# A change to a kernel

A Trainium2 kernel in raw Bass. Each change is traced through the code before it is run; then its result is given, and at the end why.

## The inputs

From the reference program:

~~~python
D_MODEL = 1024
BATCH = 1
SEQ = 512
DEPTH = 2
A_HEADS = 8
A_HEAD_DIM = 64
A_V_DIM = 2 * A_HEAD_DIM
A_WIDTH = A_HEADS * A_V_DIM
B_HEADS = 8
B_QK_DIM = 64
B_V_DIM = 128
B_WIDTH = B_HEADS * B_V_DIM
CONV_WIDTH = 4
CHUNK = 64
Q_BLOCK = 128
ROPE_THETA = 10000.0
EPS = 1e-6
NEG_INIT = -1e30
SPLITS = (
    A_HEADS * 2 * A_HEAD_DIM,
    A_HEADS * 2 * A_HEAD_DIM,
    A_WIDTH,
    A_WIDTH,
    2 * B_HEADS * B_QK_DIM,
    B_WIDTH,
    B_HEADS,
    B_HEADS,
    B_WIDTH,
    B_WIDTH,
    D_MODEL,
    D_MODEL,
)
D_IN = sum(SPLITS)
RET_HEADS = 4
RET_QK_DIM = 128
RET_V_DIM = 256
RET_CHUNK = 128
SB_HEADS = 8
SB_HEAD_DIM = 128
SB_BLOCK = 128
D_FF = 4 * D_MODEL
ROPE_BASE = 10000.0
NORM_EPS = 1e-6
GN_EPS = 1e-5
RET_QK = RET_HEADS * RET_QK_DIM
RET_V = RET_HEADS * RET_V_DIM
SB_W = SB_HEADS * SB_HEAD_DIM
IN_SIZES = (RET_QK, RET_QK, RET_V, RET_V, SB_W, SB_W, SB_W, D_MODEL, D_MODEL)
D_IN_2 = RET_QK * 2 + RET_V * 2 + SB_W * 3 + D_MODEL * 2
def setup_inputs(seed=0):
    out = dict(first_inputs(seed))
    for name, value in second_inputs(seed + 1).items():
        if name != "x":
            out[name + "_2"] = value
    return out
def setup_inputs(seed=0):
    import zlib
    import numpy as np
    out = dict(_drawn_inputs(seed))
    spreads = {}
    factors = {'q_norm_g': 6.205,
     'k_norm_g': 5.398,
     'attn_norm_g': 3.233,
     'conv_b': 5.672,
     'igate_b': 64.0,
     'mlstm_norm_g': 7.953,
     'g_mix_2': 2.984,
     'g_final_2': 7.397,
     'g_mlp_2': 3.921}
    for name, (base, spread) in spreads.items():
        noise = np.random.default_rng([zlib.crc32(name.encode()), seed]).standard_normal(out[name].shape)
        drawn = base * np.exp(spread * noise) if base else spread * noise
        out[name] = __import__('jax').numpy.asarray(drawn.astype(out[name].dtype))
    for name, factor in factors.items():
        out[name] = (out[name] * factor).astype(out[name].dtype)
    return out
~~~

## The kernel

This version passes the check below. Parts that the changes do not touch are left out, as marked.

~~~python
import math
from contextlib import ExitStack, contextmanager
import numpy as np
import concourse.bass as bass
from concourse import mybir
F32 = mybir.dt.float32
F32R = mybir.dt.float32r
BF16 = mybir.dt.bfloat16
I32 = mybir.dt.int32
ACT = mybir.ActivationFunctionType
ALU = mybir.AluOpType
AX_X = mybir.AxisListType.X
P = 128
D = 1024
S = 512
DEPTH = 2
KT = D // P
# ... lines 18 to 22 left out
B_HEADS, B_DK, B_DV = 8, 64, 128
# ... lines 24 to 30 left out
TRI = 1280
# ... lines 32 to 53 left out
def constant_arrays():
    c = np.zeros((P, CST), np.float32)
    i = np.arange(P)
    c[:, C_IDENT:C_IDENT + P] = np.eye(P)
    c[:, C_MQ:C_MQ + P] = np.where(i[None, :] <= i[:, None], 0.0, BIG_NEG)
    key_major = np.where(i[:, None] <= i[None, :], 0.0, BIG_NEG)
    c[:, C_MS:C_MS + TB * P] = np.tile(key_major, (1, TB))
    c[:, C_MX:C_MX + P] = np.where(i[None, :] < i[:, None], 0.0, BIG_NEG)
# ... lines 62 to 64 left out
    c[:, C_SGN] = np.where(i % 64 < 32, -1.0, 1.0)
    c[:, C_EPS] = EPS
    c[:, C_GEPS] = GN_EPS
    c[:, C_ONE] = 1.0
    inv = (10000.0 ** (-np.arange(64, dtype=np.float64) / 64)).astype(np.float32)
    ang = (np.arange(S, dtype=np.float32)[None, :] * inv[i % 64][:, None]).astype(np.float64)
    rot = np.stack([np.cos(ang), np.sin(ang) * np.where(i < 64, -1.0, 1.0)[:, None]], 1)
    gamma = 1.0 - 2.0 ** (-5.0 - np.arange(R_HEADS))
# ... lines 73 to 87 stand in the diff
    def __init__(self, eng):
        self.eng, self.terms, self.n = eng, [], {}
    @contextmanager
    def loop(self, turns, **per):
        with self.eng.Fori(0, turns) as reg:
# ... lines 93 to 100 left out
    def add(self, name, k=1):
        self.n[name] = self.n.get(name, 0) + k
        return k
    def at(self, name, more=0, div=1, times=1):
        v = (self.n.get(name, 0) + more) // div * times
        for reg, per in self.terms:
            k = per.get(name, 0)
            assert k % div == 0, (name, k, div)
            if k:
                v = reg * (k // div * times) + v
        return v
# ... lines 112 to 114 left out
PANELS_B = (B_HEADS // 2) * 8
# ... lines 116 to 122 left out
NORMS = 1 + DEPTH + 2 * DEPTH
PE_MISC_L1 = 51
PE_MISC_L2 = 22
ACT_L1 = 144
ACT_A = 9
# ... lines 128 to 134 stand in the diff
DVE_R = 31
class Region:
    def __init__(self, nc, start, end):
        self.nc, self.cursor, self.end = nc, start, end
    def put(self, name, shape, dt=F32):
        size = int(np.prod(shape[1:])) * (2 if dt == BF16 else 4)
        buf = self.nc.alloc_sbuf_tensor_at(name, shape, dt, offset=self.cursor)
        self.cursor += (size + 31) // 32 * 32
        assert self.cursor <= self.end, (name, self.cursor - self.end)
        return buf
class Memory:
    def __init__(self, nc, ctx):
# ... lines 147 to 156 left out
        place = Region(nc, o_x, o_h)
        self.x = place.put("x", [P, TB, D])
        place = Region(nc, o_h, o_a)
        self.h_hi = place.put("h_hi", kts, F32R)
        self.h_lo = place.put("h_lo", kts, F32R)
        place = Region(nc, o_a, o_b)
        self.a_hi = place.put("a_hi", kts, F32R)
        self.a_lo = place.put("a_lo", kts, F32R)
        place = Region(nc, o_b, o_w)
        self.b_hi = place.put("b_hi", kts, F32R)
        self.b_lo = place.put("b_lo", kts, F32R)
        place = Region(nc, o_w, o_u)
        self.raw = place.put("raw", kw)
        self.w_hi = place.put("w_hi", kw, F32R)
        place = Region(nc, o_w, o_u)
        self.w_lo = place.put("w_lo", kw, F32R)
        place = Region(nc, o_u, o_rest)
        self.u_hi = place.put("u_hi", kts, F32R)
        self.u_lo = place.put("u_lo", kts, F32R)
        place = Region(nc, o_rest, nc.sbuf_top)
# ... lines 177 to 179 left out
        self.ident_b = place.put("ident_b", [P, P], BF16)
        self.mq_b = place.put("mq_b", [P, P], BF16)
        self.mx_b = place.put("mx_b", [P, P], BF16)
        self.ms_b = place.put("ms_b", [P, TB * P], BF16)
        self.prm = place.put("prm", [P, 48])
        self.sm = place.put("sm", [P, 96])
        self.gcol = place.put("gcol", [P, B_HEADS, TB])
        self.ecol = place.put("ecol", [P, B_HEADS, TB])
        self.pcol = place.put("pcol", [P, 2, TB])
        end = place.cursor
        place = Region(nc, end, nc.sbuf_top)
        self.cos = place.put("cos", [P, S])
        self.sin = place.put("sin", [P, S])
# ... lines 193 to 203 stand in the diff
        place = Region(nc, at_cos, nc.sbuf_top)
        self.om = place.put("om", [P, TRI])
        self.stk_lo = place.put("stk_lo", [P, S], F32R)
        place = Region(nc, o_u + 2 * tile, o_rest)
        self.xn = place.put("xn", [P, TB, D])
        place = Region(nc, at_cos, nc.sbuf_top)
        self.g_row = place.put("g_row", [P, D])
        self.junk = place.put("junk", [P, 512])
        place = Region(nc, o_a, o_b)
# ... lines 213 to 221 left out
        place = Region(nc, o_b, o_w)
# ... lines 223 to 232 left out
        self.erow = place.put("erow", [8, S])
        self.zrow = place.put("zrow", [8, S])
        self.p0 = place.put("p0", [P, TRI])
        self.p1 = place.put("p1", [P, TRI])
        place = Region(nc, o_u, o_rest)
# ... lines 238 to 254 left out
        place = Region(nc, o_u, o_rest)
        self.yq = place.put("yq", [P, S])
        self.yk = place.put("yk", [P, S])
        self.sgq = place.put("sgq", [P, S])
        self.sgk = place.put("sgk", [P, S])
# ... lines 260 to 271 stand in the diff
        self.svT = place.put("svT", [P, S])
        self.sv_hi = place.put("sv_hi", [P, TB, S_DH], F32R)
        self.rq = place.put("rq", [P, S])
        self.rk = place.put("rk", [P, S])
        self.rrq = place.put("rrq", [P, S])
# ... lines 277 to 286 left out
        self.sw_hi = place.put("sw_hi", [P, TRI], F32R)
        self.sw_lo = place.put("sw_lo", [P, TRI], F32R)
        place = Region(nc, o_u + 4 * S * 4, o_rest)
        self.ro = place.put("ro", [P, TB, R_DV])
        place = Region(nc, o_u + 8 * S * 4, o_rest)
        self.left = place.put("left", [P, TRI])
        place = Region(nc, o_a, o_w)
        self.up_hi = place.put("up_hi", [P, 16, S], F32R)
        self.up_lo = place.put("up_lo", [P, 16, S], F32R)
        place = Region(nc, o_u, o_rest)
# ... lines 297 to 300 left out
        place = Region(nc, o_u, o_rest)
        self.yq_lo = place.put("yq_lo", [P, S], F32R)
        self.yk_lo = place.put("yk_lo", [P, S], F32R)
        self.yq_hi = place.put("yq_hi", [P, S], F32R)
        self.yk_hi = place.put("yk_hi", [P, S], F32R)
        place = Region(nc, o_u + 4 * S * 4, o_rest)
        self.rq_lo = place.put("rq_lo", [P, S], F32R)
# ... lines 308 to 329 stand in the diff
def program(nc, t, out):
# ... lines 331 to 336 stand in the diff
        acc_free = [s["acc_free0"], s["acc_free1"]]
        acc = [m.bank[0], m.bank[1]]
        misc = m.bank[7]
        st = [m.bank[2][:, 0:512], m.bank[3][:, 0:384], m.bank[4][:, 0:256], m.bank[3][:, 384:512]]
        zt = [m.bank[3][:, 384:512], m.bank[4][:, 0:256], m.bank[3][:, 0:384], m.bank[2][:, 0:512]]
        mst = [m.bank[4][:, 0:512], m.bank[5][:, 0:384], m.bank[6][:, 0:256], m.bank[5][:, 384:512]]
        sq = [[m.bank[4 + k][:, 384:512], m.bank[6][:, 256 * k:256 * k + 256], m.bank[4 + k][:, 0:384],
               m.bank[2 + k][:, 0:512]] for k in range(2)]
# ... lines 345 to 347 left out
        turn = [m.bank[2][:, 0:512], m.bank[4][:, 0:384], m.bank[6][:, 0:384]]
        pairs = ((1, 3), (3, 2), (2, 1), (0, 0))
        pv = m.bank[3]
        xb = [m.bank[2 + i] for i in range(TB)]
        turned = [[m.bank[6], m.bank[2]], [misc, m.bank[3]], [m.bank[6], m.bank[4]], [m.bank[3], m.bank[5]]]
        block = ctx.enter_context(nc.Block())
        @block.sync
        def _(sp):
            at = Place(sp)
            def panel(w, l, n):
                slot = at.slot(RING)
                sp.wait_ge(s["used"], at.at("panel", 1))
                sp.dma_start(m.raw[:, slot], t[w][bass.ds(l, 1), bass.ds(n, 1)].squeeze(0).squeeze(0)
# ... lines 361 to 426 left out
        def _(pool):
            at = Place(pool)
            def split_panel():
# ... lines 430 to 435 left out
                nc.gpsimd.tensor_tensor(m.w_lo[:, slot], m.raw[:, slot], m.w_hi[:, slot].bitcast(F32),
                                        ALU.subtract).then_inc(s["split"], 1)
# ... lines 438 to 442 left out
        def _(pe):
# ... lines 444 to 450 left out
            def gemm(x_hi, x_lo):
                slot = at.slot(RING)
                c = at.n.get("acc", 0) % 2
                pe.wait_ge(s["split"], at.at("panel", 1))
# ... lines 455 to 462 left out
            def first_panels():
# ... lines 464 to 473 left out
                pe.wait_ge(s["split"], at.at("panel", 1))
# ... lines 475 to 478 left out
                pe.wait_ge(s["split"], at.at("panel", 2))
# ... lines 480 to 487 left out
            def project(x_hi, x_lo, tiles, ready, before, last):
# ... lines 489 to 498 left out
                for q in range(count - held):
                    pe.wait_ge(s["split"], at.at("panel", q + 1))
# ... lines 501 to 506 left out
                for b in range(TB):
                    for q in range(count - held, count):
                        if b == 0:
                            pe.wait_ge(s["split"], at.at("panel", q + 1))
# ... lines 511 to 514 left out
                    if b < TB - 1:
                        mm.then_inc(s["xb_done"], 1)
# ... lines 517 to 552 left out
            def scores():
                pe.wait_ge(s["qk_ready"], at.at("a", 1, times=2))
                pe.wait_ge(s["on_ready"], at.at("a", 1))
# ... lines 556 to 569 left out
            def weight_turns(g):
                pe.wait_ge(s["a_ready"], at.at("a", times=TB) + (1, 2, 4)[g])
                start = QOFF[groups[g][0]]
                for qb in groups[g]:
                    for sb in range(qb + 1):
                        o = QOFF[qb] + sb * P
                        mm = nc.tensor.transpose(turn[g][:, o - start:o - start + P], m.p0[:, o:o + P], m.ident[:])
                mm.then_inc(s["turned"], 1)
            def values(g):
                if g == 0:
                    pe.wait_ge(s["v_ready"], at.at("a", 1))
                    pe.wait_ge(s["max_ready"], at.at("a", times=TB) + TB)
                pe.wait_ge(s["aT_ready"], at.at("a", times=len(groups)) + (g + 1))
                for qb in groups[g]:
                    for sb in range(qb + 1):
                        o = QOFF[qb] + sb * P
                        mm = nc.tensor.matmul(pv[:, qb * P:qb * P + P], m.p1[:, o:o + P], m.v[:, sb],
                                              start=sb == 0, stop=sb == qb)
                if g == len(groups) - 1:
                    mm.then_inc(s["pv_done"], 1)
            def output_turns():
                pe.wait_ge(s["on_ready"], at.at("a", 2))
                misc_bank()
                turn4(misc, lambda b: m.o_sb[:, b]).then_inc(s["oT_done"], 1)
            def h_gemm():
                gemm(m.h_hi, m.h_lo)
            def gate_rows():
                pe.wait_ge(s["wif_ready"], at.at("layer", 1))
# ... lines 598 to 601 left out
                mm.then_inc(s["gates_done"], 1)
            def row_turns():
                pe.wait_ge(s["rows_ready"], at.at("layer", 1))
                pe.wait_ge(s["erow_ready"], at.at("layer", 1))
                misc_bank()
                pe.sem_inc(s["pe_step"], 1)
                for i, row in enumerate((m.grow, m.erow)):
                    for b in range(TB):
# ... lines 610 to 623 stand in the diff
                r = slice(64 * a, 64 * a + 64)
                for sb in range(TB):
                    keys, tok = slice(sb * P, sb * P + P), slice(sb * P, S)
                    mm = product(mst[sb], m.yk_hi[r, keys], m.yk_lo[r, keys], m.yq_hi[r, tok], m.yq_lo[r, tok],
                                 True, True)
                mm.then_inc(s["bs_done"], 1)
            def m_value_turns(a):
                pe.wait_ge(s["bvT_ready"], at.at("pair", times=2) + (a + 1))
# ... lines 632 to 644 stand in the diff
                pe.wait_ge(s["bon_ready"], at.at("pair", times=2) + (a + 1))
                misc_bank()
                turn4(misc, lambda b: m.hs[:, b]).then_inc(s["boT_done"], 1)
            def z_scores(a):
                pe.wait_ge(s["sk_lo_ready"], at.at("r", times=2) + (a + 1))
                if a == 0:
                    pe.wait_ge(s["rw_ready"], at.at("r", 2))
                for qb in ZORDER:
# ... lines 653 to 655 left out
                    mm = nc.tensor.matmul(zt[qb][:, qb * P:n], m.ident_b[:], m.mx_b[:], start=False, stop=True,
# ... lines 657 to 663 left out
            def stick_turns(a):
                pe.wait_ge(s["w_ready"], at.at("r", times=2) + (a + 1))
                for sb in (0, 1, 3, 2):
                    for qb in range(sb, TB):
                        o = ZOFF[qb] + sb * P
                        mm = nc.tensor.transpose(st[sb][:, (qb - sb) * P:(qb - sb) * P + P], m.om[:, o:o + P],
                                                 m.ident[:])
                    if sb != 1:
                        mm.then_inc(s["wT_done"], 1)
            def s_values(a):
# ... lines 674 to 676 left out
                for sb in range(TB):
                    n = S - sb * P
                    w = slice(SOFF[sb], SOFF[sb] + n)
                    mm = product(m.bank[5][:, sb * P:S], m.sv_hi[:, sb], m.sv_lo[:, sb], m.sw_hi[:, w],
                                 m.sw_lo[:, w], sb == 0, sb == TB - 1)
# ... lines 682 to 686 left out
            def r_scores():
                pe.wait_ge(s["rqk_ready"], at.at("r", 1, times=2))
                pe.wait_ge(s["bank2_free"], at.at("r", 1))
                for sb in range(TB):
                    keys, tok = slice(sb * P, sb * P + P), slice(sb * P, S)
                    mm = product(st[sb], m.rk_hi[:, keys], m.rk_lo[:, keys], m.rq_hi[:, tok], m.rq_lo[:, tok],
# ... lines 693 to 704 left out
            def r_output_turns(half):
# ... lines 706 to 708 left out
                turn4((misc, m.bank[2])[half], lambda b: m.ro[:, b, half * P:half * P + P]).then_inc(s["roT_done"], 1)
# ... lines 710 to 727 left out
            with at.loop(DEPTH, panel=PANELS_L1, acc=PANELS_L1 - PANELS_D, xb=2, norm=1, layer=1, merge=1,
                         a=A_HEADS, pair=B_HEADS // 2, misc=PE_MISC_L1):
# ... lines 730 to 757 left out
                row_turns()
                output_turns()
                at.add("a")
                at.add("layer")
                with at.loop(B_HEADS // 2, panel=8, acc=8, pair=1, misc=4):
# ... lines 763 to 769 stand in the diff
                    m_scores(0)
                    m_value_turns(1)
# ... lines 772 to 778 stand in the diff
                    h_gemm()
                    m_output_turns(1)
                    at.add("pair")
                merge()
                project_merged()
# ... lines 784 to 835 left out
        def _(act):
            at = Place(act)
            activation = nc.scalar.activation
            def own(ins):
                ins.then_inc(s["act_step"], at.add("own"))
                act.wait_ge(s["act_step"], at.at("own"))
# ... lines 842 to 862 left out
            def inv_sqrt(dst, src, scale, eps, ready):
                own(activation(dst, src, ACT.Ln, bias=eps, scale=scale))
                activation(dst, dst, ACT.Exp, scale=-0.5).then_inc(ready, 1)
# ... lines 866 to 878 left out
            def norm(gain):
                act.wait_ge(s["x_done"], at.at("proj", times=KT) + 1)
                act.dma_start(m.g_row[:], gain.to_broadcast([P, D])).then_inc(s["gain_in"], 16)
# ... lines 882 to 899 left out
            def angles_out():
                for k, angles in enumerate((m.red, m.red2)):
                    act.wait_ge(s["angles_ready"], k + 1)
                    activation(m.trig[:, k], angles[:].rearrange("p (b f) -> p b f", b=TB).unsqueeze(2)
                               .to_broadcast([P, TB, 4, 32]), ACT.Sin).then_inc(s["trig_ready"], 1)
# ... lines 905 to 935 left out
            def lambda_exponents():
                act.wait_ge(s["lam_sum"], at.at("layer", 1))
                activation(m.sm[:, 10:12], m.sm[:, 8:10], ACT.Exp).then_inc(s["lam_exp"], 1)
# ... lines 939 to 947 left out
            def group_rstd(which, sq_buf, ahead):
                act.wait_ge(s["ss_done"], at.at("a", ahead, times=2) + (which + 1))
                if which == 1:
                    own(activation(sq_buf[:], misc[:], ACT.Ln, bias=m.col[:, 2:3], scale=1.0 / A_DH))
                    act.sem_inc(s["misc_free"], 1)
                    activation(sq_buf[:], sq_buf[:], ACT.Exp, scale=-0.5).then_inc(s["rstd_ready"], 1)
                else:
                    rows = m.sm[:, 84:92]
# ... lines 956 to 958 left out
                    activation(rows, rows, ACT.Copy, scale=-(A_DH ** -0.5)).then_inc(s["rstd_ready"], 1)
            def values_out(ahead):
# ... lines 961 to 963 left out
                act.sem_inc(s["v_ready"], 1)
            def exponentials():
                for j, qb in enumerate(order):
                    act.wait_ge(s["max_ready"], at.at("a", times=TB) + (j + 1))
                    w = slice(QOFF[qb], QOFF[qb] + (qb + 1) * P)
                    for k, p in enumerate((m.p0, m.p1)):
                        i = 2 * qb + k
                        ins = activation(p[:, w], p[:, w], ACT.Exp, bias=m.sm[:, 20 + i:21 + i], scale=-1.0,
                                         accum_out=m.sm[:, 28 + i:29 + i])
                    ins.then_inc(s["p_ready"], 1)
            def turned_out(g):
                act.wait_ge(s["turned"], at.at("a", times=len(groups)) + (g + 1))
                o = QOFF[groups[g][0]]
                activation(m.p1[:, o:o + turn[g].shape[-1]], turn[g], ACT.Copy).then_inc(s["aT_ready"], 1)
# ... lines 978 to 993 left out
            def gate_rows():
                act.wait_ge(s["gates_done"], at.at("layer", 1))
                own(activation(m.g16[:], misc[0:16, :], ACT.Identity, bias=m.prm[0:16, BIASES:BIASES + 1]))
                act.sem_inc(s["misc_free"], 1)
                act.dma_start(m.frow[:], m.g16[8:16]).then_inc(s["f_in"], 16)
                act.wait_ge(s["f_in"], at.at("layer", 1, times=16))
                own(activation(m.lrow[:], m.frow[:], ACT.Abs))
                own(activation(m.lrow[:], m.lrow[:], ACT.Exp, scale=-1.0))
                activation(m.lrow[:], m.lrow[:], ACT.Ln, bias=m.col[0:8, 4:5]).then_inc(s["row_ln_ready"], 1)
            def gate_floor():
                act.wait_ge(s["rows_m_ready"], at.at("layer", 1))
                activation(m.erow[:], m.erow[:], ACT.Exp, scale=-1.0).then_inc(s["erow_ready"], 1)
            def m_sigmoid(src, dst, ready_src):
# ... lines 1007 to 1019 stand in the diff
                act.wait_ge(s["bvT_done"], at.at("pair", times=2) + (a + 1))
                own(activation(m.va[a][:, :, 0:B_DV], misc[:].rearrange("p (b e) -> p b e", e=P), ACT.Copy))
                act.sem_inc(s["misc_free"], 1)
                act.sem_inc(s["bv_ready"], 1)
            def m_rstd(a):
                act.wait_ge(s["hs_ready"], at.at("pair", times=2) + (a + 2))
# ... lines 1026 to 1028 left out
                inv_sqrt(m.sm[:, 72:76], m.sm[:, 68:72], 1.0 / B_DV, m.col[:, 2:3], s["b_rstd_ready"])
            def m_o_gate(a):
                act.wait_ge(s["gate_ready"], at.at("pair", times=2) + (a + 1))
                sigmoid_out(m.og, s["og_ready"], free=True)
            def stick_kept(a):
                for i, (o, n) in enumerate(ST_BANKS):
                    act.wait_ge(s["z_done"], at.at("r", times=6) + (3 * a + i + 1))
                    activation(m.om[:, o:o + n], m.bank[2 + i][:, 0:n], ACT.Sigmoid,
                               scale=-1.0).then_inc(s["om_ready"], 1)
            def stick_weights_high(a):
                for i, (o, n) in enumerate(ST_BANKS):
                    act.wait_ge(s["wT_done"], at.at("r", times=6) + (3 * a + i + 1))
                    activation(m.sw_hi[:, o:o + n], m.bank[2 + i][:, 0:n], ACT.Copy).then_inc(s["sw_hi_ready"], 1)
            def s_values_out(a):
                act.wait_ge(s["svT_done"], at.at("r", times=2) + (a + 1))
                activation(m.sv_hi[:].rearrange("p b e -> p (b e)"), misc[:], ACT.Copy).then_inc(s["sv_hi_ready"], 1)
# ... lines 1045 to 1071 left out
            act.dma_start(m.g_row[:], t["gain_0"].to_broadcast([P, D])).then_inc(s["gain_in"], 16)
# ... lines 1073 to 1077 left out
            with at.loop(DEPTH, panel=PANELS_L1, acc=PANELS_L1 - PANELS_D, norm=1, proj=1, layer=1, a=A_HEADS,
                         pair=B_HEADS // 2, u=KT, own=ACT_L1) as l:
# ... lines 1080 to 1101 left out
                    head_rstd()
                    sigmoid_out(m.sg, s["sig_ready"], free=False)
                    at.add("a")
                log_exp_tables()
# ... lines 1106 to 1118 stand in the diff
                    m_sigmoid(m.yk, m.sgk, s["yk_ready"])
                    copy_out(m.vTb, s["bvT_ready"])
                    log_exp_tables()
                    m_decays(0)
                    m_values_out(0)
                    copy_out(m.vTb, s["bvT_ready"])
# ... lines 1125 to 1134 left out
                    at.add("pair")
# ... lines 1136 to 1141 left out
                norm(t["gain_1"][bass.ds(l, 1)])
# ... lines 1143 to 1145 left out
            with at.loop(DEPTH, panel=PANELS_L2, acc=PANELS_L2 - PANELS_D - 2 * PANELS_DOWN, norm=2, proj=3,
                         r=R_HEADS, u=KT, up=32, own=ACT_L2) as l:
                with at.loop(R_HEADS, panel=12, acc=12, r=1, own=ACT_R) as i:
                    sigmoid_tables()
                    act.wait_ge(s["rw_ready"], at.at("r", 1))
                    act.dma_start(m.dec[:], t["decay"][:, bass.ds(i, 1)].squeeze(1)).then_inc(s["dec_in"], 16)
# ... lines 1152 to 1156 left out
                    high_part(m.stq_hi, s["stq_ready"], S_DH ** -0.5)
# ... lines 1158 to 1161 left out
                    high_part(m.stk_hi, s["sk_ready"], 1.0)
# ... lines 1163 to 1198 left out
        def _(dve):
            at = Place(dve)
            tt, ts, stt = nc.vector.tensor_tensor, nc.vector.tensor_scalar, nc.vector.scalar_tensor_tensor
# ... lines 1202 to 1205 left out
            def own(ins):
                ins.then_inc(s["dve_step"], at.add("own"))
                dve.wait_ge(s["dve_step"], at.at("own"))
# ... lines 1209 to 1216 left out
            def split(hi, lo, src, ready):
                own(ts(hi, src, 1.0, None, ALU.mult))
                tt(lo, src, hi.bitcast(F32), ALU.subtract).then_inc(ready, 1)
# ... lines 1220 to 1237 left out
            def add_block(c, b):
                if b < TB - 1:
                    dve.wait_ge(s["xb_done"], at.at("proj4", times=TB - 1) + (b + 1))
# ... lines 1241 to 1243 left out
                tt(xs, xs, xb[b][:], ALU.add).then_inc(s["x_done"], 1)
# ... lines 1245 to 1261 left out
            def lambdas():
                dve.wait_ge(s["prm_in"], at.at("layer", 1, times=PRM_DMAS * 16))
                own(ts(m.wif_hi[:], m.wif[:], 1.0, None, ALU.mult))
                tt(m.wif_lo[:], m.wif[:], m.wif_hi[:].bitcast(F32), ALU.subtract).then_inc(s["wif_ready"], 1)
                own(tt(m.lqp[:], m.lqk[:].rearrange("p (a two) d -> p a two d", two=2)[:, :, 0],
# ... lines 1267 to 1270 left out
                own(ts(gain, lam_init, -1.0, 1.0, ALU.mult, ALU.add))
                own(tt(gain, gain, m.prm[:, G_A:G_A + 1], ALU.mult))
                dve.wait_ge(s["lam_exp"], at.at("layer", 1))
                own(tt(neg_lambda, m.sm[:, 11:12], m.sm[:, 10:11], ALU.subtract))
                own(tt(neg_lambda, neg_lambda, lam_init, ALU.subtract))
# ... lines 1276 to 1279 left out
            def gate_rows():
                dve.wait_ge(s["row_ln_ready"], at.at("layer", 1))
                own(ts(m.fcum[:], m.frow[:], 0.0, None, ALU.min))
                own(tt(m.fcum[:], m.fcum[:], m.lrow[:], ALU.subtract))
# ... lines 1284 to 1291 stand in the diff
                own(tt(rot[:], rot[:], sin[:], ALU.mult))
                ins = tt(x[:], x[:], rot[:], ALU.add)
                if rstd is not None:
                    own(ins)
                    dve.wait_ge(*rstd[1])
                    ins = tt(x[:], x[:], rstd[0][:], ALU.mult)
                own(ins)
            def rotate_qk(which, ahead):
# ... lines 1300 to 1304 left out
                split(hi[:], lo[:], x[:], s["qk_ready"])
# ... lines 1306 to 1336 left out
            def head_normalised():
                dve.wait_ge(s["o_rstd_ready"], at.at("a", 1))
                own(tt(m.sm[:, 56:60].unsqueeze(2), m.sm[:, 52:56].unsqueeze(2),
                       m.sm[:, 36:44].rearrange("p (b k) -> p b k", k=2)[:, :, 0:1], ALU.mult))
                tt(m.o_sb[:], pv[:].rearrange("p (b e) -> p b e", e=P),
                   m.sm[:, 56:60].unsqueeze(2).to_broadcast([P, TB, P]), ALU.mult).then_inc(s["on_ready"], 1)
            def head_gate():
                dve.wait_ge(s["sig_ready"], at.at("a", 1))
                c = take_panel()
                own(tt(m.sz[:], acc[c][:], m.sg[:], ALU.mult))
                dve.sem_inc(acc_free[c], 1)
            def head_branch(k):
                dve.wait_ge(s["oT_done"], at.at("a", 1))
                own(stt(m.sz[:], misc[:], m.prm[:, G_A_SCALED:G_A_SCALED + 1], m.sz[:], ALU.mult, ALU.mult))
                dve.sem_inc(s["misc_free"], 1)
                split(tile(m.a_hi, k), tile(m.a_lo, k), m.sz[:], s["branch_a"])
            def convolve(y, kt, ready):
                c = panel_done()
                a = acc[c]
                w = [m.prm[:, bass.ds(kt + (CONV_W + KT * tap), 1)] for tap in range(A_TAPS)]
                own(ts(y[:], a[:], w[A_TAPS - 1], m.prm[:, bass.ds(kt + CONV_B, 1)], ALU.mult, ALU.add))
# ... lines 1358 to 1360 left out
                dve.sem_inc(acc_free[c], 1)
                dve.sem_inc(ready, 1)
            def m_weights(a):
                dve.wait_ge(s["e_ready"], at.at("pair", times=2) + (a + 1))
# ... lines 1365 to 1371 stand in the diff
                outs = [m.bank[2 + k][:, 0:2 * (B_DV + 4)].rearrange("p (b e) -> p b e", e=B_DV + 4) for k in range(2)]
                den, mag = m.sm[:, 56:60], m.sm[:, 60:64]
                for k in range(2):
                    ins = nc.vector.tensor_copy(den[:, 2 * k:2 * k + 2], outs[k][:, :, B_DV])
                own(ins)
                own(stt(mag, den, -1.0, den, ALU.mult, ALU.max))
                own(tt(mag, mag, m.ecol[:, bass.ds(j * 2 + a, 1)].squeeze(1), ALU.max))
                own(nc.vector.reciprocal(den, mag))
                for k in range(2):
                    ins = tt(m.hs[:, 2 * k:2 * k + 2], outs[k][:, :, 0:B_DV],
                             den[:, 2 * k:2 * k + 2].unsqueeze(2).to_broadcast([P, 2, B_DV]), ALU.mult)
                ins.then_inc(s["hs_ready"], 1)
            def m_normalised(a):
                dve.wait_ge(s["b_rstd_ready"], at.at("pair", times=2) + (a + 1))
                tt(m.hs[:], m.hs[:], m.sm[:, 72:76].unsqueeze(2).to_broadcast([P, TB, B_DV]),
                   ALU.mult).then_inc(s["bon_ready"], 1)
            def m_gate(a):
                dve.wait_ge(s["zg_ready"], at.at("pair", times=2) + (a + 1))
                take_panel()
                c = take_panel()
                own(tt(m.gate[:], acc[c][:], m.zg[:], ALU.mult))
                dve.sem_inc(acc_free[c], 1)
                dve.wait_ge(s["og_ready"], at.at("pair", times=2) + (a + 1))
                own(tt(m.gate[:], m.gate[:], m.og[:], ALU.mult))
                dve.sem_inc(s["gate_ready"], 1)
            def m_branch(j, a):
                dve.wait_ge(s["boT_done"], at.at("pair", times=2) + (a + 1))
                own(stt(m.gate[:], misc[:], m.prm[:, G_B:G_B + 1], m.gate[:], ALU.mult, ALU.mult))
                dve.sem_inc(s["misc_free"], 1)
                split(tile(m.b_hi, j * 2 + a), tile(m.b_lo, j * 2 + a), m.gate[:], s["branch_b"])
            def merge():
                with at.loop(KT, panel=4, acc=4, u=1, own=4) as n:
# ... lines 1404 to 1406 left out
                    own(tt(m.sig_a[:], acc[c][:], m.sig_a[:], ALU.mult))
# ... lines 1408 to 1411 left out
                    own(tt(m.sig_b[:], acc[c][:], m.sig_b[:], ALU.mult))
                    dve.sem_inc(acc_free[c], 1)
                    own(tt(m.sig_a[:], m.sig_a[:], m.sig_b[:], ALU.add))
                    split(tile(m.u_hi, n), tile(m.u_lo, n), m.sig_a[:], s["u_ready"])
                    at.add("u")
            def stick_query_low(a):
                dve.wait_ge(s["stq_ready"], at.at("r", times=2) + (a + 1))
# ... lines 1419 to 1421 left out
            def stick_key_low(a):
                dve.wait_ge(s["sk_ready"], at.at("r", times=2) + (a + 1))
# ... lines 1424 to 1426 left out
                dve.sem_inc(s["sk_lo_ready"], 1)
# ... lines 1428 to 1449 left out
            def stick_values_low(a):
                dve.wait_ge(s["sv_hi_ready"], at.at("r", times=2) + (a + 1))
# ... lines 1452 to 1509 left out
            def r_branch(i, half):
                dve.wait_ge(s["roT_done"], at.at("r", times=2) + (half + 1))
                own(tt(m.rg[half][:], (misc, m.bank[2])[half][:], m.rg[half][:], ALU.mult))
                dve.sem_inc(s[("misc_free", "bank2_free")[half]], 1)
# ... lines 1514 to 1534 left out
            for x in (m.red, m.red2):
                ts(x[:], x[:], SIN_MAX, -SIN_MAX, ALU.min, ALU.max).then_inc(s["angles_ready"], 1)
# ... lines 1537 to 1546 left out
            for dst, src in ((m.ident_b, m.ident[:]), (m.mq_b, m.cst[:, C_MQ:C_MQ + P]),
                             (m.ms_b, m.cst[:, C_MS:C_MS + TB * P]), (m.mx_b, m.cst[:, C_MX:C_MX + P])):
                nc.vector.tensor_copy(dst[:], src).then_inc(s["masks_ready"], 1)
            ts(m.grp[:], m.cst[:, C_GRP:C_GRP + P], 1.0, None, ALU.mult).then_inc(s["masks_ready"], 1)
            lambdas()
            dve.wait_ge(s["sin_ready"], 1)
            with at.loop(DEPTH, panel=PANELS_L1, acc=PANELS_L1 - PANELS_D, norm=1, proj4=2, layer=1, a=A_HEADS,
                         pair=B_HEADS // 2, u=KT, own=DVE_L1):
# ... lines 1555 to 1576 left out
                dve.wait_ge(s["rowsT_done"], at.at("layer", 1))
                cols_ps = misc[:, 0:64].rearrange("p (i b h) -> p i h b", i=2, h=B_HEADS)
                nc.vector.tensor_copy(m.gcol[:], cols_ps[:, 0])
                own(nc.vector.tensor_copy(m.ecol[:], cols_ps[:, 1]))
                dve.sem_inc(s["misc_free"], 1)
                head_gate()
                head_branch(A_HEADS - 1)
                at.add("a")
                for va in m.va:
# ... lines 1586 to 1595 stand in the diff
                    dve.wait_ge(s["bsig_ready"], at.at("pair", times=2) + 1)
                    own(stt(m.yq[:], m.yq[:], B_DK ** -0.5, m.sgq[:], ALU.mult, ALU.mult))
                    dve.wait_ge(s["bsig_ready"], at.at("pair", times=2) + 2)
                    own(tt(m.yk[:], m.yk[:], m.sgk[:], ALU.mult))
                    split(m.yq_hi[:], m.yq_lo[:], m.yq[:], s["bqk_ready"])
                    split(m.yk_hi[:], m.yk_lo[:], m.yk[:], s["bqk_ready"])
# ... lines 1602 to 1611 left out
                    at.add("pair")
# ... lines 1613 to 1615 left out
            with at.loop(DEPTH, panel=PANELS_L2, acc=PANELS_L2 - PANELS_D - 2 * PANELS_DOWN, norm=2, proj4=6,
                         r=R_HEADS, u=KT, up=32, own=DVE_L2):
                with at.loop(R_HEADS, panel=12, acc=12, r=1, own=DVE_R) as i:
# ... lines 1619 to 1621 left out
                    split(m.rq_hi[:], m.rq_lo[:], m.rq[:], s["rqk_ready"])
                    dve.wait_ge(s["rotk2_in"], at.at("r", 1, times=32))
                    rotate(m.rk, m.rrk, m.cos, m.sin, None)
                    split(m.rk_hi[:], m.rk_lo[:], m.rk[:], s["rqk_ready"])
# ... lines 1626 to 1666 left out
def lay_out(inputs):
# ... lines 1668 to 1675 left out
    def rows(w):
# ... lines 1677 to 1709 left out
~~~

## The check

Each version is built for the chip and then run in the instruction-level simulator with its race detector on. The run must end, and the outputs must be finite and agree with the reference within bounds. A version can fail by a data race, a semaphore race, a deadlock, NaN or inf, wrong values, a read of memory that it has not written, or a refusal by the build. The simulator fills memory that was never written with NaN and refuses most reads of bytes that still belong to an earlier tile.

## Change 1, to the kernel above

~~~diff
--- before.py
+++ after.py
@@ -73,15 +73,11 @@
     diff = np.arange(S)[None, :] - i[:, None]
     dec = np.where(diff[None] >= 0, gamma[:, None, None] ** np.maximum(diff, 0)[None], 0.0)
     dec = (dec * R_DK ** -0.5).transpose(1, 0, 2)
-    sel = np.zeros((B_HEADS, B_HEADS, P), np.float32)
-    for h in range(B_HEADS):
-        sel[h, h] = 1.0
     lam = np.array([[0.8 - 0.6 * math.exp(-0.3 * (l % DEPTH))] for l in range(DEPTH + 1)], np.float32)
     return {
         "cst": c,
         "rot2": rot.astype(np.float32),
         "decay": np.ascontiguousarray(dec.astype(np.float32)),
-        "sel": sel,
         "lam_init": lam,
     }
 class Place:
@@ -128,7 +124,7 @@
 ACT_B = 10
 ACT_L2 = 102
 ACT_R = 7
-DVE_L1 = 280
+DVE_L1 = 278
 DVE_A = 15
 DVE_B = 28
 DVE_L2 = 190
@@ -193,11 +189,6 @@
         at_cos = place.cursor
         place = Region(nc, at_cos, nc.sbuf_top)
         self.negg = place.put("negg", [8, S])
-        self.negg_hi = place.put("negg_hi", [8, S], F32R)
-        self.selp = place.put("selp", [8, 2, P])
-        self.selp_r = place.put("selp_r", [8, 2, P], F32R)
-        place = Region(nc, at_cos, nc.sbuf_top)
-        self.negg_lo = place.put("negg_lo", [8, S], F32R)
         place = Region(nc, at_cos, nc.sbuf_top)
         self.sig_a = place.put("sig_a", [P, S])
         self.sig_b = place.put("sig_b", [P, S])
@@ -260,12 +251,15 @@
         self.vTb = place.put("vTb", [P, S])
         self.va0 = place.put("va0", [P, TB, B_DV + 4])
         self.va1 = place.put("va1", [P, TB, B_DV + 4])
-        self.e = place.put("e", [P, TRI])
+        self.e0 = place.put("e0", [P, TRI])
         self.hs = place.put("hs", [P, TB, B_DV])
         self.h_sq = place.put("h_sq", [P, TB, B_DV])
         self.og = place.put("og", [P, S])
         self.zg = place.put("zg", [P, S])
         self.gate = place.put("gate", [P, S])
+        self.e1 = place.put("e1", [P, TRI])
+        self.row = place.put("row", [P, 2, S])
+        self.row_diag = place.put("row_diag", [P, 2, S])
         place = Region(nc, o_u, o_rest)
         self.stq_hi = place.put("stq_hi", [P, S], F32R)
         self.stk_hi = place.put("stk_hi", [P, S], F32R)
@@ -308,22 +302,22 @@
         self.rk_lo = place.put("rk_lo", [P, S], F32R)
         self.rq_hi = place.put("rq_hi", [P, S], F32R)
         self.rk_hi = place.put("rk_hi", [P, S], F32R)
-        self.va = [self.va0, self.va1]
+        self.va, self.e = [self.va0, self.va1], [self.e0, self.e1]
         self.rvT, self.rg = [self.rvT0, self.rvT1], [self.rg0, self.rg1]
         self.m, self.mm = [self.m0, self.m1], [self.mm0, self.mm1]
         self.bank = [ctx.enter_context(nc.psum_tensor(f"bank{i}", [P, 512], F32)) for i in range(8)]
 SEMAPHORES = """
 raw_in0 raw_in1 raw_in2 raw_in3 acc_free0 acc_free1 split out_ready out_done used w_step pv_done h_ready
 misc_free xn_ready xT_done sq_ready ss_done vT_ready vT_done qk_ready scores_done rows_begun score1_done a_ready p_ready turned
-v_ready aT_ready on_ready oT_done wif_ready gates_done rows_ready erow_ready pe_step rowsT_done sel_in
-hs_ready gb_done bqk_ready bs_done bvT_ready bvT_done bw_ready bv_ready bpv_done bon_ready boT_done sk_ready
+v_ready aT_ready on_ready oT_done wif_ready gates_done rows_ready erow_ready pe_step rowsT_done row_in
+hs_ready row_out bqk_ready bs_done bvT_ready bvT_done bw_ready bv_ready bpv_done bon_ready boT_done sk_ready
 z_done svT_ready svT_done om_ready w_ready wT_done sw_hi_ready sw_ready sv_ready so_free so_done rvT_ready rvT_done rqk_ready
 rs_done rw_ready rv_ready rpv_done ro_ready roT_done branch_a branch_b u_ready const_in masks_ready up_ready
 act_step x_done gain_in rms_ready h_hi_ready prm_in rstd_ready max_ready o_rstd_ready f_in row_ln_ready
 rows_m_ready bsig_ready pcol_ready e_ready b_rstd_ready gate_ready og_ready sA_ready sB_ready mask_in
 pos_in angles_ready sin_ready lam_sum lam_exp rot_q_in rot_k_in sig_ready yq_ready yk_ready zg_ready table_in
 dec_in rotq2_in rotk2_in rsig_ready var_ready r_rstd_ready up_sq_ready gfin_in dve_step stats_step x_in0 x_in1
-x_in2 x_in3 xb_done bank2_free sel_ready stq_ready sk_lo_ready sv_hi_ready
+x_in2 x_in3 xb_done bank2_free diag_ready stq_ready sk_lo_ready sv_hi_ready
 rv_hi_ready trig_ready trigT_done
 rom_ready rw_hi_ready
 """.split()
@@ -331,6 +325,7 @@
     ctx = ExitStack()
     with ctx:
         m = Memory(nc, ctx)
+        rows = nc.dram_tensor("rows", (B_HEADS // 2, 2 * S), F32, kind="Internal").ap()
         s = {name: ctx.enter_context(nc.semaphore(name)) for name in SEMAPHORES}
         x_in = [s[f"x_in{b}"] for b in range(TB)]
         raw_in = [s[f"raw_in{i}"] for i in range(RING)]
@@ -610,14 +605,6 @@
                         mm = nc.tensor.transpose(misc[:, (i * TB + b) * 8:(i * TB + b) * 8 + 8],
                                                  row[:, b * P:b * P + P], m.ident[0:8, 0:8])
                 mm.then_inc(s["rowsT_done"], 1)
-            def spread_gate(a):
-                pe.wait_ge(s["sel_ready"], at.at("pair", 1))
-                pe.wait_ge(s["hs_ready"], at.at("pair", times=2) + (a + 1))
-                for bank in (2, 3):
-                    nc.tensor.matmul(m.bank[bank][:], m.selp_r[:, a], m.negg_lo[:], start=True, stop=False)
-                    nc.tensor.matmul(m.bank[bank][:], m.selp_r[:, a], m.negg_hi[:], start=False, stop=bank == 2)
-                nc.tensor.matmul(m.bank[3][:], m.ident_b[:], m.ms_b[:], start=False,
-                                 stop=True).then_inc(s["gb_done"], 1)
             def m_scores(a):
                 if a == 0:
                     pe.wait_ge(s["bqk_ready"], at.at("pair", 1, times=2))
@@ -632,13 +619,14 @@
                 misc_bank()
                 turn4(misc, lambda b: m.vTb[:, b * P:b * P + P]).then_inc(s["bvT_done"], 1)
             def m_values(a):
+                pe.wait_ge(s["hs_ready"], at.at("pair", times=2) + (a + 1))
                 pe.wait_ge(s["bw_ready"], at.at("pair", times=2) + (a + 1))
                 pe.wait_ge(s["bv_ready"], at.at("pair", times=2) + (a + 1))
                 for qb in range(TB):
                     o = (qb % 2) * (B_DV + 4)
                     for sb in range(qb + 1):
                         w = SOFF[sb] + (qb - sb) * P
-                        mm = nc.tensor.matmul(m.bank[2 + qb // 2][:, o:o + B_DV + 1], m.e[:, w:w + P],
+                        mm = nc.tensor.matmul(m.bank[2 + qb // 2][:, o:o + B_DV + 1], m.e[a][:, w:w + P],
                                               m.va[a][:, sb, 0:B_DV + 1], start=sb == 0, stop=sb == qb)
                 mm.then_inc(s["bpv_done"], 1)
             def m_output_turns(a):
@@ -763,7 +751,6 @@
                     h_gemm()
                     h_gemm()
                     h_gemm()
-                    spread_gate(0)
                     h_gemm()
                     m_value_turns(0)
                     h_gemm()
@@ -772,7 +759,6 @@
                     h_gemm()
                     m_values(0)
                     m_scores(1)
-                    spread_gate(1)
                     h_gemm()
                     m_output_turns(0)
                     m_values(1)
@@ -1007,13 +993,13 @@
                 act.wait_ge(ready_src, at.at("pair", 1))
                 activation(dst[:], src[:], ACT.Sigmoid).then_inc(s["bsig_ready"], 1)
             def m_decays(a):
-                act.wait_ge(s["gb_done"], at.at("pair", times=2) + (a + 1))
+                act.wait_ge(s["diag_ready"], at.at("pair", times=2) + (a + 1))
                 act.wait_ge(s["pcol_ready"], at.at("pair", 1))
                 for sb in range(TB):
                     bias, o = m.pcol[:, a, sb:sb + 1], SOFF[sb]
-                    ins = activation(m.e[:, o:o + P], m.bank[3][:, sb * P:sb * P + P], ACT.Exp, bias=bias)
+                    ins = activation(m.e[a][:, o:o + P], m.row_diag[:, a, sb * P:sb * P + P], ACT.Exp, bias=bias)
                     if sb < TB - 1:
-                        ins = activation(m.e[:, o + P:o + S - sb * P], m.bank[2][:, (sb + 1) * P:S], ACT.Exp,
+                        ins = activation(m.e[a][:, o + P:o + S - sb * P], m.row[:, a, (sb + 1) * P:S], ACT.Exp,
                                          bias=bias)
                 ins.then_inc(s["e_ready"], 1)
             def m_values_out(a):
@@ -1106,13 +1092,17 @@
                 exponentials()
                 for g in range(len(groups)):
                     turned_out(g)
+                act.wait_ge(s["rows_ready"], at.at("layer", 1))
+                act.dma_start(rows.rearrange("j (a t) -> (j a) t", a=2), m.negg[:]).then_inc(s["row_out"], 16)
                 head_rstd()
                 gate_floor()
                 sigmoid_out(m.sg, s["sig_ready"], free=False)
                 at.add("a")
                 at.add("layer")
+                act.wait_ge(s["row_out"], at.at("layer", times=16))
                 with at.loop(B_HEADS // 2, panel=8, acc=8, pair=1, own=ACT_B) as j:
-                    act.dma_start(m.selp[:], t["sel"][:, bass.ds(j * 2, 2)]).then_inc(s["sel_in"], 16)
+                    act.dma_start(m.row[:].rearrange("p a t -> p (a t)"),
+                                  rows[bass.ds(j, 1)].to_broadcast([P, 2 * S])).then_inc(s["row_in"], 16)
                     skip_panel()
                     m_sigmoid(m.yq, m.sgq, s["yq_ready"])
                     skip_panel()
@@ -1284,8 +1274,7 @@
                 own(nc.vector.tensor_tensor_scan(m.frow[:], m.fcum[:], m.zrow[:], 0.0, ALU.add, ALU.add))
                 own(tt(m.grow[:], m.g16[0:8], m.frow[:], ALU.subtract))
                 own(nc.vector.tensor_tensor_scan(m.erow[:], m.grow[:], m.grow[:], BIG_NEG, ALU.max, ALU.max))
-                own(ts(m.negg[:], m.erow[:], -1.0, None, ALU.mult))
-                split(m.negg_hi[:], m.negg_lo[:], m.negg[:], s["rows_ready"])
+                ts(m.negg[:], m.erow[:], -1.0, None, ALU.mult).then_inc(s["rows_ready"], 1)
                 tt(m.erow[:], m.erow[:], m.frow[:], ALU.add).then_inc(s["rows_m_ready"], 1)
             def rotate(x, rot, cos, sin, rstd):
                 tt(x[:], x[:], cos[:], ALU.mult)
@@ -1365,7 +1354,7 @@
                 dve.wait_ge(s["bs_done"], at.at("pair", times=2) + (a + 1))
                 for sb in range(TB):
                     w = slice(SOFF[sb], SOFF[sb] + S - sb * P)
-                    ins = tt(m.e[:, w], mst[sb], m.e[:, w], ALU.mult)
+                    ins = tt(m.e[a][:, w], mst[sb], m.e[a][:, w], ALU.mult)
                 ins.then_inc(s["bw_ready"], 1)
             def m_output(j, a):
                 dve.wait_ge(s["bpv_done"], at.at("pair", times=2) + (a + 1))
@@ -1586,10 +1575,11 @@
                     nc.vector.memset(va[:, :, B_DV:B_DV + 1], 1.0)
                 at.add("layer")
                 with at.loop(B_HEADS // 2, panel=8, acc=8, pair=1, own=DVE_B) as j:
-                    dve.wait_ge(s["sel_in"], at.at("pair", 1, times=16))
-                    ts(m.selp_r[:], m.selp[:], 1.0, None, ALU.mult).then_inc(s["sel_ready"], 1)
                     ts(m.pcol[:], m.gcol[:, bass.ds(j * 2, 2)], 1.0, None, ALU.mult).then_inc(s["pcol_ready"], 1)
                     convolve(m.yq, j, s["yq_ready"])
+                    dve.wait_ge(s["row_in"], at.at("pair", 1, times=16))
+                    for a in range(2):
+                        tt(m.row_diag[:, a], m.row[:, a], m.ms_b[:], ALU.add).then_inc(s["diag_ready"], 1)
                     convolve(m.yk, j + 4, s["yk_ready"])
                     take_panel()
                     take_panel()
~~~

### Trace

**Step 1. The hunks.**
- `constant_arrays` loses `sel`.
- `DVE_L1` goes from 280 to 278.
- `negg_hi`, `selp`, `selp_r` and `negg_lo` go; `negg` stays at `at_cos`.
- `e` becomes `e0`; `e1`, `row` and `row_diag` are added after `gate` in the `o_u` region; `m.e` is a list.
- Semaphores: `sel_in`→`row_in`, `gb_done`→`row_out`, `sel_ready`→`diag_ready`.
- A DRAM tensor `rows` (4, 1024) is added.
- PE loses `spread_gate` (banks 2, 3); `m_values` gains the `hs_ready` wait and `m.e[a]`.
- ACT: `m_decays` reads `row_diag`/`row` instead of PSUM; a store of `negg` follows `turned_out`; a wait on `row_out` follows; a broadcast load per pair replaces the `selp` load.
- DVE: `negg` is written without `own` or split; `m_weights` uses `m.e[a]`; `selp_r` goes; two mask adds come after the first `convolve`.

**Step 2. Own counts.** `own(ts(m.negg...))` and the `own` inside `split` disappear, two per layer: 280−2=278. In the pair body the removed `ts(m.selp_r...)` carried no `own`, and the new `tt` carries none, so `DVE_B` stays 28. The new ACT lines have no `own`, so `ACT_B` stays 10.

**Step 3. `negg` and `erow` on DVE.** Now `ts(m.negg, m.erow)` is followed directly by `tt(m.erow, m.erow, m.frow)`. Does the second overwrite what the first still reads? Its data inputs were finished by the `own` on the scan, so there is no read after write. What remains is a write after read on one in-order queue. The Trainium skill's VectorE page says VectorE is strict FIFO in its queue and warns of read-after-write, not of this. The later op consumes `erow` through the same pipeline behind the earlier one, so each element is likely read before its replacement can emerge. This closes with a small residue.

`rows_ready` still rises once per layer. PE's `row_turns` needs `grow` and `erow`: `grow` was `own`ed, and `erow_ready` is waited for separately.

**Step 4. Store and load of `rows`.** ACT waits `rows_ready` ≥ layer+1, so `negg` is complete. The view `(j a) t` is 8×512, which matches `negg` [8, 512]: head 2j+a lands in row j, half a. After `at.add("layer")`, `at.at("layer", times=16)` is 16 in layer 0 and 32 in layer 1; each store adds 16. The first load therefore follows a landed store, as the DMA page demands. Layer 1's store rewrites `rows` after layer 0's last load, whose `row_in` DVE met before `diag_ready`, which ACT met. `negg` may be overlaid by `sig_a` or `g_row` later; ACT's `row_out` wait precedes those.

**Step 5. Does the earlier `rows_ready` wait on ACT block?** It now stands before `head_rstd()`. If DVE ran `gate_rows` only after `head_normalised`, which waits `o_rstd_ready`, the two would block each other. The DVE lines 1555 to 1576 are left out. What is printed: `gate_rows` on DVE needs only `row_ln_ready`, from ACT's own `gate_rows`, and ACT's following `gate_floor` already waits on `rows_m_ready`. No printed line shows the harmful order; this stays open.

**Step 6. Pair loop semaphores.** Pair 0: ACT issues the load and `row_in` reaches 16; DVE waits 16 after `convolve(m.yq)`, then `diag_ready` becomes 1 and 2; `m_decays(0)` waits 1, `m_decays(1)` waits 2. Middle, layer 0 pair 2: `row_in` 48, `diag_ready` 5 and 6. Last, layer 1 pair 3: 128, then 15 and 16. The load waits on nothing from DVE in its own pair, so no cycle arises. ACT reads `m.row` directly; DVE's `row_in` wait precedes `diag_ready`, which orders it.

**Step 7. `row` reused by the next pair.** The load of pair j+1 overwrites `row`. Its DVE readers ended before `diag_ready` 2j+2, met by ACT. Its ACT readers are `m_decays(0)` and `m_decays(1)`. The tail of ACT's pair body is partly unseen, but `m_values_out` contains an `own`, and `m_rstd(1)` waits on `hs_ready`, which depends on `e_ready` through `m_weights` and `m_values`. So those reads completed. `row_diag` is rewritten only after the next `row_in`, later than the same reads.

**Step 8. `e0` and `e1`.** `m_decays(1)` now writes `e1`, so it need not await `m_values(0)`. Reuse in the next pair: `m_values(a)` ended before `bpv_done`, hence before `hs_ready`, which ACT meets in `m_rstd`. `m_weights(a)` waits `e_ready` and `bs_done` for its own count.

**Step 9. Banks 2 and 3 on PE.** `spread_gate(a)` carried the wait protecting them. `m_values(0)` of pair 0 now waits `hs_ready` 1; `m_rstd` waits `a+2`, so one increment precedes the loop, though its line is unseen. `m_values(1)` waits 2, which is `m_output(0)` having read both banks. Next pair's `m_values(0)` waits 3, `m_output(1)`. No printed reader is left uncovered. For banks 4 to 6, `m_scores(1)` follows `m_values(0)`, whose `bw_ready` wait marks DVE's reads of `mst` done. `m_scores(0)` has `bqk_ready`, and for a later pair it also follows `m_values(1)`.

**Step 10. Values.** Before, bank 2 held row 2j+a of `negg` on every partition and bank 3 added `ms_b`. Now `row` and `row_diag` hold those sums. The diagonal block uses `row_diag`, the rest `row`, with the same offsets. `tt` with one fp32 and one bf16 SBUF input, all at partition 0, is legal; the skill's quadrant rule is not touched. Broadcast from DRAM copies the `g_row` pattern.

**Step 11. Space and overlay.** Up to `gate`: 5·2048+2·2112+5120+2·2048+3·2048=29824 bytes. `e1` ends at 34944, `row` at 39040, `row_diag` at 43136. The bounds are in lines 147 to 156, left out. `xn` takes 16384 bytes from `o_u + 2 * tile`; if `tile` is one 16 KiB block, the region holds 49152. The total cannot be formed.

A second question is the first load: it lands at 34944 to 39040 while DVE still runs `head_gate` and `head_branch`, and PE `output_turns`. Those touch `sz`, `sg` and `o_sb`, whose places are unseen. ACT has no wait for them. Seventeen lines of attention buffers (238 to 254) at 2048 bytes each would end at 34816, below `row`, but that is no proof. `e1` and `row_diag` are written later, behind DVE work that follows the branch. At the merge, `u_lo` overlays `e1` only after `bpv_done`.

**Step 12. Forecast.** No printed line gives a fault. The riskiest new access is the pair-0 load into `row` beside the last attention head; its closing line would be the unseen buffer placement, and the ordering within the loop is closed by `diag_ready` and `hs_ready`. A race there, a block at `rows_ready`, and a region overflow remain as lesser chances. The version is expected to pass.

Verdict before the run: it passes the check (chance of passing: 71 in 100).

### Result

The version passed the check.

## Why change 1 passed

A near version failed with a data race:

~~~text
RaceCondition: Single-core race (core 0)
WRITE(e_130) without proper synchronization with prior op READ(e_130) which is PE instruction #1509, but this WRITE is only synchronized with PE instructions through #1508.
Prior Instruction I-2057 :  PE Matmult wait:S[bv_ready]>=R[PE_tmp_1949] out=[dt.float32@bank2_set:[[512, 128], [1, 129]]] in=[dt.float32@va0_128_set:[[528, 128], [1, 129]], dt.float32@e_130_set:[[1280, 128], [1, 128]]] start_tensor_calc=True stop_tensor_calc=True tile_size=(128, 128) tile_position=(0, 0) 
[cut]
~~~

From that version to this one:

~~~diff
--- before.py
+++ after.py
@@ -252,5 +252,5 @@
         self.va0 = place.put("va0", [P, TB, B_DV + 4])
         self.va1 = place.put("va1", [P, TB, B_DV + 4])
-        self.e = place.put("e", [P, TRI])
+        self.e0 = place.put("e0", [P, TRI])
         self.hs = place.put("hs", [P, TB, B_DV])
         self.h_sq = place.put("h_sq", [P, TB, B_DV])
@@ -258,4 +258,5 @@
         self.zg = place.put("zg", [P, S])
         self.gate = place.put("gate", [P, S])
+        self.e1 = place.put("e1", [P, TRI])
         self.row = place.put("row", [P, 2, S])
         self.row_diag = place.put("row_diag", [P, 2, S])
@@ -302,5 +303,5 @@
         self.rq_hi = place.put("rq_hi", [P, S], F32R)
         self.rk_hi = place.put("rk_hi", [P, S], F32R)
-        self.va = [self.va0, self.va1]
+        self.va, self.e = [self.va0, self.va1], [self.e0, self.e1]
         self.rvT, self.rg = [self.rvT0, self.rvT1], [self.rg0, self.rg1]
         self.m, self.mm = [self.m0, self.m1], [self.mm0, self.mm1]
@@ -626,5 +627,5 @@
                     for sb in range(qb + 1):
                         w = SOFF[sb] + (qb - sb) * P
-                        mm = nc.tensor.matmul(m.bank[2 + qb // 2][:, o:o + B_DV + 1], m.e[:, w:w + P],
+                        mm = nc.tensor.matmul(m.bank[2 + qb // 2][:, o:o + B_DV + 1], m.e[a][:, w:w + P],
                                               m.va[a][:, sb, 0:B_DV + 1], start=sb == 0, stop=sb == qb)
                 mm.then_inc(s["bpv_done"], 1)
@@ -997,7 +998,7 @@
                 for sb in range(TB):
                     bias, o = m.pcol[:, a, sb:sb + 1], SOFF[sb]
-                    ins = activation(m.e[:, o:o + P], m.row_diag[:, a, sb * P:sb * P + P], ACT.Exp, bias=bias)
+                    ins = activation(m.e[a][:, o:o + P], m.row_diag[:, a, sb * P:sb * P + P], ACT.Exp, bias=bias)
                     if sb < TB - 1:
-                        ins = activation(m.e[:, o + P:o + S - sb * P], m.row[:, a, (sb + 1) * P:S], ACT.Exp,
+                        ins = activation(m.e[a][:, o + P:o + S - sb * P], m.row[:, a, (sb + 1) * P:S], ACT.Exp,
                                          bias=bias)
                 ins.then_inc(s["e_ready"], 1)
@@ -1354,5 +1355,5 @@
                 for sb in range(TB):
                     w = slice(SOFF[sb], SOFF[sb] + S - sb * P)
-                    ins = tt(m.e[:, w], mst[sb], m.e[:, w], ALU.mult)
+                    ins = tt(m.e[a][:, w], mst[sb], m.e[a][:, w], ALU.mult)
                 ins.then_inc(s["bw_ready"], 1)
             def m_output(j, a):
~~~

The easiest place to break is the decay buffer. The removed `spread_gate(1)` stood on PE after `m_values(0)`, and `m_decays(1)` waited on its `gb_done`; that chain kept head 1's exponentials from overwriting `e` while PE still read it. `m_decays` now waits only on `diag_ready` and `pcol_ready`. DVE raises `diag_ready` for both heads at once, after `convolve(m.yq, ...)`, before any value matmul of that pair, so the wait says nothing about PE's reads of `e` there.

What keeps it right is `self.va, self.e = [self.va0, self.va1], [self.e0, self.e1]` with `m.e[a]` in every reader and writer: head 1 writes `e1` while PE reads `e0`. Reuse in the next pair is ordered through `bpv_done`, then `hs_ready`, which ACT meets in `m_rstd`.

The near version had one `e`. Its message names a write of `e_130` against the matmul reading `e_130` with `va0`, waiting on `bv_ready`, into bank2: head 0's `m_values`. The writer was synchronised only through PE instruction #1508, not #1509. The message does not print the writer. By the printed code it is `m_decays(1)` on ACT: the other next writer, `m_weights(1)`, waits on the `bs_done` that PE raises after `m_values(0)`. The rule comes from the code and the message: a write on another engine than the last reader's must wait on something the last reader precedes.

The trace in hindsight. The forecast was right. Step 8 decided it: "`m_decays(1)` now writes `e1`, so it need not await `m_values(0)`", with next-pair reuse closed through `bpv_done` and `hs_ready`. Step 9 covered the other wait that left with `spread_gate`. The recounted figures hold: 278, 16 and 128 for `row_in`, 16 for `diag_ready`, 29824 to 43136 bytes. No step's conclusion is false. Step 3 credits the VectorE page with the strict FIFO queue; the pages that state it are those on TensorE and PSUM.

Steps 5 and 11 rested on left-out lines (DVE's order around `gate_rows`; the placement of `sz`, `sg`, `o_sb` and the region bounds). The pass settles, for the checker, the block at `rows_ready`, the overflow and the first load into `row`. Step 3's write-after-read residue raised no report in the simulator; that settles nothing about the chip (not run). Step 12 named the load into `row` as riskiest, while the near run broke on `e`.

To carry over. When a change removes a PE step whose semaphore another engine awaited before refilling a buffer, check what else orders that refill after the buffer's last matmul read, or whether each head now has its own buffer.
